# A change to a kernel

A Trainium2 kernel in raw Bass. Each change is traced through the code before it is run; then its result is given, and at the end why.

## The inputs

From the reference program:

~~~python
D_MODEL = 1024
BATCH = 1
SEQ = 256
DEPTH = 2
ROPE_THETA = 10000.0
EPS = 1e-6
LN_EPS = 1e-5
MLA_H = 8
MLA_NOPE = 64
MLA_ROPE = 32
MLA_V = 64
Q_LORA = 256
KV_LORA = 128
ATTN_BLOCK = 128
GDN_H = 4
GDN_DK = 128
GDN_DV = 128
CONV_W = 4
GDN_CHUNK = 64
ML_H = 4
ML_DK = 64
ML_DV = 128
ML_CHUNK = 64
SWA_H = 8
SWA_KV = 2
SWA_D = 64
WINDOW = 128
N_EXPERTS = 64
N_GROUPS = 8
TOPK_GROUPS = 4
TOP_K = 8
D_EXPERT = 256
D_SHARED = 256
ROUTED_SCALE = 2.5
DISPATCH_BLOCK = 128
DN_ALPHA = (2 * DEPTH) ** 0.25
DN_BETA = (8 * DEPTH) ** -0.25
EV_SIZES = (Q_LORA, KV_LORA + MLA_ROPE, GDN_H * GDN_DK, GDN_H * GDN_DK, GDN_H * GDN_DV, GDN_H, GDN_H, GDN_H * GDN_DV)
OD_SIZES = (ML_H * ML_DK, ML_H * ML_DK, ML_H * ML_DV, ML_H, ML_H, ML_H * ML_DV, SWA_H * SWA_D, SWA_KV * SWA_D, SWA_KV * SWA_D)
EV_IN = sum(EV_SIZES)
OD_IN = sum(OD_SIZES)
EV_MIX = MLA_H * MLA_V + GDN_H * GDN_DV
OD_MIX = ML_H * ML_DV + SWA_H * SWA_D
kernel_name = "hybrid_mla_gdn_mlstm_swa_moe_deepnorm"
~~~

The reference program's inputs, by name, type and shape:

~~~text
x: float32 [1, 256, 1024]
positions: int32 [1, 256]
ev_w_in: float32 [1, 1024, 2472]
mla_q_norm: float32 [1, 256]
mla_w_qb: float32 [1, 256, 768]
mla_kv_norm: float32 [1, 128]
mla_w_kvb: float32 [1, 128, 1024]
gdn_conv: float32 [1, 4, 1536]
gdn_a_log: float32 [1, 4]
gdn_dt_bias: float32 [1, 4]
gdn_norm: float32 [1, 128]
ev_w_out: float32 [1, 1024, 1024]
od_w_in: float32 [1, 1024, 2312]
mlstm_b_i: float32 [1, 4]
mlstm_b_f: float32 [1, 4]
mlstm_norm: float32 [1, 512]
swa_sinks: float32 [1, 8]
od_w_out: float32 [1, 1024, 1024]
ln1_g: float32 [2, 1024]
ln1_b: float32 [2, 1024]
router_w: float32 [2, 1024, 64]
router_b: float32 [2, 64]
moe_w_gate: float32 [2, 64, 1024, 256]
moe_w_up: float32 [2, 64, 1024, 256]
moe_w_down: float32 [2, 64, 256, 1024]
shared_w_gate: float32 [2, 1024, 256]
shared_w_up: float32 [2, 1024, 256]
shared_w_down: float32 [2, 256, 1024]
ln2_g: float32 [2, 1024]
ln2_b: float32 [2, 1024]
~~~

## The kernel

This version passes the check below. Parts that the changes do not touch are left out, as marked.

~~~python
from contextlib import ExitStack
import numpy as np
import concourse.bass as bass
from concourse import mybir
F32 = mybir.dt.float32
BF16 = mybir.dt.bfloat16
F32R = mybir.dt.float32r
I32 = mybir.dt.int32
ALU = mybir.AluOpType
ACT = mybir.ActivationFunctionType
AX = mybir.AxisListType
P = 128
D = 1024
S = 256
NT = S // P
KD = D // P
HALF = KD // 2
BANK = 512
N_EXP = 64
# ... lines 20 to 35 left out
SHARED_UP, SHARED_DOWN = 3, 4
# ... lines 37 to 118 left out
    k.psum = ctx.enter_context(nc.psum_tensor("psum", [P, 8, BANK], F32))
# ... lines 120 to 170 left out
EXPERT_SEMAPHORES = dict(
    experts="router gu0a gu0b gu1a gu1b dn0 dn1 dn_norm dn_tokens",
    moe="mixed variance1 root1 normed1 tables shared_w shared_wd xT_psum xT dve x_high parts logits scores selected places "
            "table_sb table_dram "
            "table_back shared_up shared_h shared_silu shared_hT_psum shared_hT "
            "match early_match early_gather early_xsel match_bf quad_gates slot_gates gates_read silu h up up_half gather_a gather_b xsel_a xsel_b turned turned_sb "
            "gates matchT half_combined match_turned high_a high_b low_a low_b "
            "down_a down_b combined "
# ... lines 179 to 199 left out
def output_and_experts(nc, k, d, layer, x, s, border, chunks, mixer, out=None, fetch_next=None):
# ... lines 201 to 206 left out
        end += -(-size // 32) * 32
        assert end <= SHARED_OFFSET
        return at(name, shape, dt, place)
    w1 = named(**layer_norm_tiles(lambda n, sh: sb(f"mix_{n}", sh), at("mix_resid", [P, NT, D], F32, RESID_OFFSET)))
    w = named(**layer_norm_tiles(sb, at("resid", [P, NT, D], F32, RESID_OFFSET)))
    x_low = at("x_low", [P, NT, KD, P], F32R, RESID_OFFSET)
    x_high = sb("x_high", [P, NT, KD, P], F32R)
    match = sb("match", [P, NT, 8, CAPACITY], F32R)
    match_bf = sb("match_bf", [P, 8, NT, CAPACITY], BF16)
    quad_gates = sb("quad_gates", [P, NT, 8, 3], BF16)
    xsel = sb("x_selected", [P, KD, 8 * SLOTS])
    shared_w = mixer.shared_w if layer else at("shared_weights", [P, 2, KD, FE], F32, SHARED_OFFSET - 8 * KF * D)
    high = at("out_high", [P, D], F32R, SHARED_OFFSET)
    low = at("out_low", [P, D], F32R, SHARED_OFFSET + 4 * D)
    matchT = at("matchT", [P, 4, P], F32R, SHARED_OFFSET + 8 * D)
    shared_wd = k.mixT[:].rearrange("p (j c) t -> p j (c t)", j=KF)
    silu = sb("silu", [P, FE])
    h = sb("h", [P, FE])
    slot_gate = sb("slot_gate", [P, 4])
    hT = at("hT", [P, KF * P], F32, end)
    score = sb("score", [P, NT, N_EXP])
    biased = sb("biased", [P, NT, N_EXP])
    top8 = sb("top8", [P, NT * GROUPS, 8])
    gscore = sb("group_score", [P, NT, GROUPS])
    ranked = sb("ranked_groups", [P, NT, GROUPS])
    cap = sb("group_cap", [P, NT, GROUPS])
    best8 = sb("best8", [P, NT, 8])
    taken = sb("taken", [P, NT, N_EXP])
    sel = sb("sel", [P, NT, N_EXP])
    sel_bf = sb("sel_bf", [P, NT, N_EXP], BF16)
    gsum = sb("gsum", [P, NT])
    ginv = sb("ginv", [P, NT])
    gate = sb("gate", [P, NT, N_EXP])
    gate_parts = sb("gate_parts", [P, NT, N_EXP, 3], BF16)
    place = sb("place", [P, NT, N_EXP])
    sh = sb("shared_h", [P, NT, FE])
    ssilu = sb("shared_silu", [P, NT, FE])
    shT = sb("shared_hT", [P, NT, KF, P])
    count = sb("expert_tokens", [MAX_OVER, NT, N_EXP])
    over1 = sb("over_32", [MAX_OVER, NT, N_EXP])
    over2 = sb("over_64", [MAX_OVER, NT, N_EXP])
    c1 = sb("extra", [MAX_OVER, N_EXP])
    c2 = sb("earlier_expert", [MAX_OVER, N_EXP])
    c3 = sb("extra_before", [MAX_OVER, N_EXP])
    table = sb("table", [MAX_OVER, 4])
    table_i = sb("table_i", [MAX_OVER, 4], I32)
    back_i = at("back_i", [P, MAX_OVER, 4], I32, SHARED_OFFSET + 15 * D)
    back = at("back", [P, MAX_OVER, 4], F32, SHARED_OFFSET + 13 * D)
    shifted = at("shifted", [P, NT, 2], F32, SHARED_OFFSET + 14 * D)
    third_down = [k.ln[:], k.x[:]]
    up_ps, last_ps = k.psum[:, 6, :], k.psum[:, 7, :]
    gather_bank = (4, 5, 7, 4, 5, 7, 4, 5)
    first_bank = (6, 4, 5, 7)
    shared_bank = (1, 5)
    def peeled(q, quad):
        return isinstance(q, int) and q == quad
    def turn_bank(early):
        return 7 if early else 6
    def filled(kk):
        return xsel[:, kk, :].rearrange("p (e t s) -> p t e s", e=8, t=NT)
    def gathered(kk):
        return k.psum[:, gather_bank[kk], :].rearrange("p (t e s) -> p t e s", t=NT, e=8)
    gu = [[x.gu0a, x.gu0b], [x.gu1a, x.gu1b]]
    def up_view(par, e, kk):
        half = k.w_up[2 * par + kk // HALF][:].rearrange("p a k f -> p (a k f)")
        return half.rearrange("p (e a k f) -> p e a k f", e=2, a=2, k=HALF)[:, e, :, kk % HALF, :]
    def pe_up(par, i, landed, taken=None, by_tiles=False):
        for kk in range(KD):
            if kk % HALF == 0:
                nc.tensor.wait_ge(gu[par][kk // HALF], landed)
            if by_tiles and kk % 2 == 0:
                nc.tensor.wait_ge((s.xsel_a, s.xsel_b)[kk // 2 % 2], 2 * (kk // 4) + 2)
            if taken is not None and kk == KD - 2:
                nc.tensor.wait_ge(s.xsel_a, taken)
            if taken is not None and kk == KD - 1:
                nc.tensor.wait_ge(s.xsel_b, taken)
            for e in range(2):
                own = (2 * i + e) * SLOTS
                last = nc.tensor.matmul(k.psum[e * SLOTS:(e + 1) * SLOTS, 6, :], xsel[:, kk, own:own + SLOTS],
                                        up_view(par, e, kk), start=kk == 0, stop=kk == KD - 1)
# ... lines 287 to 296 stand in the diff
                cols = slice(t * 8 * CAPACITY, (t + 1) * 8 * CAPACITY)
                for part in (x_high, x_low):
                    last = nc.tensor.matmul(k.psum[:, gather_bank[kk], cols], part[:, t, kk, :],
                                            match[:, t].rearrange("p e s -> p (e s)"), start=part is x_high, stop=part is x_low)
            last.then_inc((s.gather_a, s.gather_b)[kk % 2], 1)
    def first_gathered(j):
        return k.psum[:, first_bank[j], :].rearrange("p (c e s) -> p c e s", c=2, e=8)
    def first_filled(j, t):
        return xsel[:, 2 * j:2 * j + 2, :].rearrange("p c (e t s) -> p c t e s", e=8, t=NT)[:, :, t]
    def pe_first_gather(t, j):
        for c in range(2):
            cols = slice(c * 8 * CAPACITY, (c + 1) * 8 * CAPACITY)
            for part in (x_high, x_low):
                last = nc.tensor.matmul(k.psum[:, first_bank[j], cols], part[:, t, 2 * j + c, :],
                                        match[:, t].rearrange("p e s -> p (e s)"), start=part is x_high, stop=part is x_low)
        return last
    def pe_gather_two(bank):
        for c in range(4):
            for t in range(NT):
                cols = slice(c * P + t * 2 * CAPACITY, c * P + (t + 1) * 2 * CAPACITY)
                for part in (x_high, x_low):
                    last = nc.tensor.matmul(k.psum[:, bank, cols], part[:, t, 4 * (bank - 4) + c, :],
                                            match[:, t, 0:2, :].rearrange("p e s -> p (e s)"), start=part is x_high,
                                            stop=part is x_low)
        return last
    def two_filled(first):
        return [xsel[:, first:first + 4, 0:P].rearrange("p c (e t s) -> p c t e s", e=2, t=NT)[:, :, t] for t in range(NT)]
    def two_gathered(bank):
        return [k.psum[:, bank, :].rearrange("p (c t e s) -> p c t e s", c=4, t=NT, e=2)[:, :, t] for t in range(NT)]
    def pe_slot_gates(pairs=4):
        for j in range(pairs):
            for e in range(2):
                for t in range(NT):
                    own = (e * NT + t) * CAPACITY
                    last = nc.tensor.matmul(k.psum[own:own + CAPACITY, 7, 3 * j:3 * j + 3], match_bf[:, 2 * j + e, t, :],
                                            quad_gates[:, t, 2 * j + e, :], start=True, stop=True)
        return last
    def pe_turn(early=False):
        for j in range(KF):
            last = nc.tensor.transpose(k.psum[:, turn_bank(early), j * P:(j + 1) * P], h[:, j * P:(j + 1) * P], k.ident[:])
        return last
    def pe_turn_match(pairs=4):
        for i in range(pairs):
            last = nc.tensor.matmul(k.psum[:, 5, i * P:(i + 1) * P], match_bf[:, 2 * i:2 * i + 2].rearrange("p e t s -> p (e t s)"),
                                    k.ident_bf[:], start=True, stop=True)
        return last
    def pe_combine(i, step, begin=False, done=None):
        for o in (high, low):
            for t in range(NT):
                for half in range(2):
                    e = half if step == 0 else 1 - half
                    rows = slice((e * NT + t) * CAPACITY, (e * NT + t + 1) * CAPACITY)
                    last = nc.tensor.matmul(k.psum[:, 2 * t + half, :], matchT[rows, i, :], o[rows, half * BANK:(half + 1) * BANK],
                                            start=begin and step == 0 and o is high, stop=True, skip_group_check=True)
                    if done is not None and o is low:
                        last.then_inc(done, 1)
        return last
    def pe_last_combine(half, step):
        for o in (high, low):
            for t in range(NT):
                e = t if step == 0 else 1 - t
                rows = slice((e * NT + t) * CAPACITY, (e * NT + t + 1) * CAPACITY)
                last = nc.tensor.matmul(k.psum[:, 2 * t + half, :], matchT[rows, 3, :], o[rows, half * BANK:(half + 1) * BANK],
                                        start=False, stop=True, skip_group_check=True)
        return last
    def pe_down(places, half, bank):
        for j in range(KF):
            for e in range(2):
                last = nc.tensor.matmul(k.psum[e * SLOTS:(e + 1) * SLOTS, bank, :], hT[:, j * P + e * SLOTS:j * P + (e + 1) * SLOTS],
                                        places[e][:, j, half * BANK:(half + 1) * BANK],
                                        start=j == 0, stop=j == KF - 1)
        return last
    def flat(ap):
        return ap.rearrange("p a b -> p (a b)")
    dn = [x.dn0, x.dn1]
    def sync(sp):
        mixer.sync(sp)
        mixer.over(sp)
        if layer == 0:
            sp.dma_start(shared_w[:].rearrange("p a k f -> p (a k f)"), d.shared_up[layer]).then_inc(s.shared_w, 16)
# ... lines 377 to 408 left out
        with sp.If(n_over > 0):
            sp.wait_ge(s.combined, PAIRS)
            with sp.Fori(0, (n_over + 1) // 2) as i:
                experts = [sp.value_load(k.over_dram[bass.ds(2 * i + j, 1), 0:1], min_val=0,
                                         max_val=N_EXP - 1) for j in range(2)]
                sp.wait_ge(s.combined, i + PAIRS + 2)
# ... lines 415 to 426 left out
    def tensor(pe):
# ... lines 428 to 430 left out
        for t in range(NT):
            mixer.mixed_tile(pe, t)
            for half in range(2):
                output_product(nc, k, t, half, chunks, begin=False).then_inc(s.mixed, 1)
# ... lines 435 to 446 left out
                                        start=kk == 0, stop=kk == KD - 1)
            last.then_inc(s.logits, 1)
        def shared_up(t, rows):
            for kk in rows:
                last = nc.tensor.matmul(k.psum[:, shared_bank[t], :], k.xT[:, kk, t * P:(t + 1) * P], shared_w[:, :, kk, :],
                                        start=kk == 0, stop=kk == KD - 1)
            return last
        def places(t):
            pe.wait_ge(s.selected, t + 1)
            nc.tensor.matmul(k.psum[:, 3 * t, N_EXP:2 * N_EXP], k.before_bf[:], sel_bf[:, t, :], start=True, stop=True
                             ).then_inc(s.places, 1)
        pe.wait_ge(x.router, 32)
        turn_x(0)
        logits(0)
        pe.wait_ge(s.shared_w, 16)
        shared_up(0, range(0, 2))
        turn_x(1)
        logits(1)
        places(0)
        shared_up(0, range(2, 4))
        pe.wait_ge(s.parts, 1)
        pe.wait_ge(s.early_match, 1)
        for j in range(4):
            pe_first_gather(0, j).then_inc(s.early_gather, 1)
        places(1)
        nc.tensor.matmul(k.psum[0:MAX_OVER, 0, 2 * N_EXP:(2 + NT) * N_EXP], k.ones_bf[:, 0:MAX_OVER],
                         sel_bf[:].rearrange("p t e -> p (t e)"), start=True, stop=True).then_inc(s.places, 1)
        shared_up(0, range(4, 5))
        pe.wait_ge(s.parts, NT)
        pe.wait_ge(s.match, 1)
        for j in range(4):
            pe.wait_ge(s.early_xsel, j + 1)
            pe_first_gather(1, j).then_inc((s.gather_a, s.gather_b)[j % 2], 2)
        def shared_down(t, half):
            for j in range(KF):
                nc.tensor.matmul(k.psum[:, 2 * t + half, :], shT[:, t, j, :], shared_wd[:, j, half * BANK:(half + 1) * BANK],
                                 start=False, stop=True, skip_group_check=True)
        def first_two_pairs():
            pe_up(0, 0, 16, by_tiles=True).then_inc(s.up, 1)
            pe.wait_ge(s.quad_gates, 1)
            pe.wait_ge(s.match_bf, 1)
            pe_slot_gates().then_inc(s.slot_gates, 1)
            shared_up(0, range(5, KD)).then_inc(s.shared_up, 1)
            pe.wait_ge(s.h, 1)
            pe_turn(early=True).then_inc(s.turned, 1)
            pe_up(1, 1, 16).then_inc(s.up, 1)
            pe_turn_match().then_inc(s.match_turned, 1)
            pe.wait_ge(s.turned_sb, 1)
            pe.wait_ge(dn[0], 16)
            pe_down(k.w_down[0:2], 0, 4).then_inc(s.down_a, 1)
            pe_down(k.w_down[0:2], 1, 7).then_inc(s.down_b, 1)
            pe.wait_ge(s.shared_h, 1)
            pe.wait_ge(s.h, 2)
            pe.wait_ge(s.matchT, 1)
            pe.wait_ge(s.low_a, 1)
            pe.wait_ge(s.low_b, 1)
            pe_combine(0, 0, begin=True).then_inc(s.half_combined, 1)
            pe_turn(early=True).then_inc(s.turned, 1)
            pe.wait_ge(s.half_combined, 1)
            pe_combine(0, 1).then_inc(s.combined, 1)
            pe.wait_ge(s.turned_sb, 2)
            pe.wait_ge(dn[1], 16)
            pe_down(k.w_down[2:4], 0, 4).then_inc(s.down_a, 1)
            pe_down(k.w_down[2:4], 1, 7).then_inc(s.down_b, 1)
        def shared_turn():
            pe.wait_ge(s.shared_h, NT)
            for t in range(NT):
                for j in range(KF):
                    last = nc.tensor.transpose(k.psum[:, 5, (t * KF + j) * P:(t * KF + j + 1) * P], sh[:, t, j * P:(j + 1) * P],
                                               k.ident[:])
            last.then_inc(s.shared_hT_psum, 1)
        def pair(q, i, first=False, final=False):
            p, par = 4 * q + i, i % 2
            slots, turn = (2 * par, 2 * par + 1), 2 * q + i // 2
            if i == 0:
                pe.wait_ge(s.xsel_a, 4 * q + 3)
                pe.wait_ge(s.xsel_b, 4 * q + 3)
            if peeled(q, SHARED_UP) and i == 1:
                pe.wait_ge(s.matchT, q + 1)
                shared_up(1, range(KD)).then_inc(s.shared_up, 1)
            if peeled(q, SHARED_UP) and i == 2:
                shared_turn()
            if peeled(q, SHARED_UP) and i == 3:
                pe.wait_ge(s.shared_hT, 1)
                pe.wait_ge(s.shared_wd, 16)
            if peeled(q, SHARED_DOWN):
                shared_down(i // 2, i % 2)
            pe.wait_ge(s.h, p)
            pe_up(par, i, 16 * (turn + 1), 4 * q + 4 if i == 0 else None).then_inc(s.up, 1)
            pe.wait_ge(s.low_a, p)
# ... lines 537 to 554 stand in the diff
                pe.wait_ge(x.dn_norm, 16)
                pe.wait_ge(x.dn_tokens, 16)
            else:
                down_places = [k.w_down[slot] for slot in slots]
                pe.wait_ge(dn[par], 16 * (turn + 1) if par else 16 * turn)
            if i == 3 and not final:
                pe.wait_ge(s.xsel_a, 4 * q + 8)
                pe.wait_ge(s.gates_read, q + 2)
            pe_down(down_places, 0, 4).then_inc(s.down_a, 1)
            pe_down(down_places, 1, 7).then_inc(s.down_b, 1)
        first_two_pairs()
        for i in range(2, 4):
            pair(0, i, first=True)
        with pe.Fori(1, SHARED_UP) as q:
            for i in range(4):
                pair(q, i)
        for q in (SHARED_UP, SHARED_DOWN):
            for i in range(4):
                pair(q, i)
        with pe.Fori(SHARED_DOWN + 1, QUADS - 1) as q:
            for i in range(4):
                pair(q, i)
        for i in range(3):
            pair(QUADS - 1, i, final=True)
        pe.wait_ge(s.table_back, 16)
        n_over = pe.value_load(k.over_dram[0:1, 2:3], min_val=0, max_val=MAX_OVER)
        pair(QUADS - 1, 3, final=True)
        pe.wait_ge(s.low_a, PAIRS)
        with pe.If(n_over < 1):
            for half in range(2):
                if half:
                    pe.wait_ge(s.low_b, PAIRS)
                pe_last_combine(half, 0).then_inc(s.half_combined, 1)
                pe.wait_ge(s.half_combined, PAIRS + half)
                pe_last_combine(half, 1).then_inc(s.y_ready, NT)
        with pe.If(n_over > 0):
            pe.wait_ge(s.low_b, PAIRS)
            pe_combine(3, 0).then_inc(s.half_combined, 1)
            pe.wait_ge(s.half_combined, PAIRS)
            pe_combine(3, 1).then_inc(s.combined, 2)
            nc.tensor.transpose(k.psum[:, 6, 0:P], k.ident[:], k.ident[:]).then_inc(s.combined, 1)
            with pe.Fori(0, (n_over + 1) // 2) as i:
                pe.wait_ge(s.match_bf, 2 * i + QUADS + 2)
                pe_slot_gates(1)
                pe_gather_two(4)
                pe_gather_two(5).then_inc(s.gather_a, 1)
                pe.wait_ge(s.xsel_a, i + 4 * QUADS + 1)
                pe.wait_ge(s.xsel_b, i + 4 * QUADS + 1)
                pe.wait_ge(gu[1][0], 96 * i + 16 * (PAIRS // 2) + 96)
                pe_up(1, 0, 16 * (PAIRS // 2)).then_inc(s.up, 1)
                pe.wait_ge(s.h, i + PAIRS + 1)
                pe_turn(early=True)
                pe_turn_match(1).then_inc(s.turned, 1)
                pe.wait_ge(s.turned_sb, 2 * i + PAIRS + 2)
                pe_down(k.w_down[2:4], 0, 4)
                pe_down(k.w_down[2:4], 1, 7).then_inc(s.down_b, 1)
                pe.wait_ge(s.low_a, 2 * i + PAIRS + 2)
                pe_combine(0, 0).then_inc(s.half_combined, 1)
                pe.wait_ge(s.half_combined, i + PAIRS + 1)
                pe_combine(0, 1).then_inc(s.combined, 1)
            nc.tensor.transpose(k.psum[:, 6, 0:P], k.ident[:], k.ident[:]).then_inc(s.y_ready, 2 * NT)
    def scalar(act):
        mixer.scalar(act)
        act.wait_ge(s.eps, 1)
        nc.scalar.activation(w1.early[:], w1.ln_eps[:], ACT.Sqrt)
        def root1(t):
            act.wait_ge(s.variance1, t + 1)
            nc.scalar.activation(w1.root[:, t:t + 1], w1.meanvar[:, t, 1:2], ACT.Sqrt,
                                 bias=w1.ln_eps[:, 0:1]).then_inc(s.root1, 1)
        def take_xT(t):
            for b in range(2):
                act.wait_ge(s.xT_psum, 2 * t + b + 1)
                nc.scalar.copy(k.xT[:, 4 * b:4 * b + 4, t * P:(t + 1) * P],
                               k.psum[:, 4 + b, :].rearrange("p (c n) -> p c n", c=4)).then_inc(s.xT, 1)
        def high_part(t):
            act.wait_ge(s.normed1, t + 1)
            nc.scalar.copy(x_high[:, t].rearrange("p k c -> p (k c)"), k.x[:, t, :]).then_inc(s.x_high, 1)
        def scores(t):
            act.wait_ge(s.logits, t + 1)
            nc.scalar.activation(score[:, t, :], k.psum[:, 3 * t, 0:N_EXP], ACT.Sigmoid).then_inc(s.scores, 1)
        root1(0)
        high_part(0)
        take_xT(0)
        root1(1)
        nc.scalar.activation(w1.early[:], w1.ln_eps[:], ACT.Sigmoid)
        scores(0)
        take_xT(1)
        high_part(1)
        scores(1)
        nc.scalar.activation(w1.early[:], w1.ln_eps[:], ACT.Silu)
        def shared_silu(t):
            act.wait_ge(s.shared_up, t + 1)
            nc.scalar.activation(ssilu[:, t, :], k.psum[:, shared_bank[t], 0:FE], ACT.Silu).then_inc(s.shared_silu, 1)
        def take_selected(taken):
            for c in range(KD // 2):
                act.wait_ge(s.gather_a, taken + c + 1)
                nc.scalar.copy(filled(2 * c), gathered(2 * c)).then_inc(s.xsel_a, 1)
        for j in range(4):
            act.wait_ge(s.early_gather, j + 1)
            nc.scalar.copy(first_filled(j, 0), first_gathered(j)).then_inc(s.early_xsel, 1)
        for j in (0, 2):
            act.wait_ge(s.gather_a, j + 2)
            nc.scalar.copy(first_filled(j, 1), first_gathered(j)).then_inc(s.xsel_a, 2)
        def take_silu(p):
            act.wait_ge(s.up, p + 1)
            nc.scalar.activation(silu[:], up_ps[:, 0:FE], ACT.Silu).then_inc(s.silu, 1)
        def take_turned(p, early=False):
            act.wait_ge(s.turned, p + 1)
            nc.scalar.copy(hT[:], k.psum[:, turn_bank(early), 0:FE]).then_inc(s.turned_sb, 1)
        def take_match(q):
            act.wait_ge(s.match_turned, q + 1)
            nc.scalar.copy(matchT[:].rearrange("p i n -> p (i n)"), k.psum[:, 5, :]).then_inc(s.matchT, 1)
        def take_high(p):
            act.wait_ge(s.down_a, p + 1)
            nc.scalar.copy(high[:, 0:BANK], k.psum[:, 4, :]).then_inc(s.high_a, 1)
            act.wait_ge(s.down_b, p + 1)
            nc.scalar.copy(high[:, BANK:], last_ps).then_inc(s.high_b, 1)
        def pair(q, i, final=False):
            p = 4 * q + i
            if peeled(q, SHARED_UP) and i == 1:
                shared_silu(1)
            take_silu(p)
            if i == 3 and not final:
# ... lines 678 to 683 stand in the diff
        shared_silu(0)
        take_turned(0, early=True)
        take_silu(1)
        take_match(0)
        take_high(0)
        act.wait_ge(s.table_sb, 1)
        act.dma_start(k.over_dram, table_i[:]).then_inc(s.table_dram, 16)
        take_turned(1, early=True)
        take_high(1)
        act.wait_ge(s.table_dram, 16)
        act.dma_start(back_i[:].rearrange("p b c -> p (b c)"),
                      k.over_dram.rearrange("b c -> (b c)").unsqueeze(0).to_broadcast([P, MAX_OVER * 4])
                      ).then_inc(s.table_back, 16)
        for i in (2, 3):
            pair(0, i)
        with act.Fori(1, SHARED_UP) as q:
            for i in range(4):
                pair(q, i)
        for q in (SHARED_UP, SHARED_DOWN):
            for i in range(4):
                pair(q, i)
        with act.Fori(SHARED_DOWN + 1, QUADS - 1) as q:
            for i in range(4):
                pair(q, i)
        for i in range(4):
            pair(QUADS - 1, i, final=True)
        act.wait_ge(s.table_back, 16)
        n_over = act.value_load(k.over_dram[0:1, 2:3], min_val=0, max_val=MAX_OVER)
        with act.If(n_over > 0):
            with act.Fori(0, (n_over + 1) // 2) as i:
                act.wait_ge(s.gather_a, i + 4 * QUADS + 1)
                for to, of in zip(two_filled(0), two_gathered(4)):
                    last = nc.scalar.copy(to, of)
                last.then_inc(s.xsel_a, 1)
                act.wait_ge(s.up, i + PAIRS + 1)
                nc.scalar.activation(silu[:], up_ps[:, 0:FE], ACT.Silu).then_inc(s.silu, 1)
                act.wait_ge(s.turned, i + PAIRS + 1)
                nc.scalar.copy(hT[:], last_ps[:, 0:FE]).then_inc(s.turned_sb, 1)
                nc.scalar.copy(matchT[:, 0, :], k.psum[:, 5, 0:P]).then_inc(s.turned_sb, 1)
                act.wait_ge(s.down_b, i + PAIRS + 1)
                nc.scalar.copy(high[:, 0:BANK], k.psum[:, 4, :]).then_inc(s.high_a, 1)
                nc.scalar.copy(high[:, BANK:], last_ps).then_inc(s.high_a, 1)
        if layer == 0:
            act.wait_ge(border.cleared, 1)
        nc.scalar.activation(w.early[:], w.ln_eps[:], ACT.Sqrt)
        last_root(act, 0)
        if out is not None:
            act.wait_ge(s.resid1, 2)
            scrap = xsel[:, 0:2, :].rearrange("p a b -> p (a b)")
            nc.scalar.activation(scrap, w.resid[:, 1, :], ACT.Identity, accum_out=w.total[:]).then_inc(s.act_ln, 1)
            act.wait_ge(s.act_ln, 1)
            nc.scalar.activation(w.off_mean[:], w.total[:], ACT.Copy, scale=-1.0 / D).then_inc(s.centred1, 1)
            act.wait_ge(s.centred1, 1)
            nc.scalar.activation(scrap, w.resid[:, 1, :], ACT.Square, bias=w.off_mean[:, 0:1], accum_out=w.squares[:]
                                 ).then_inc(s.act_ln, 1)
            act.wait_ge(s.act_ln, 2)
            nc.scalar.activation(w.root[:, 1:2], w.squares[:], ACT.Sqrt, scale=1.0 / D, bias=w.ln_eps[:, 0:1]).then_inc(s.root, 1)
            act.wait_ge(s.normed, 3)
            act.dma_start(out[P:, BANK:], k.x[:, 1, BANK:]).then_inc(s.stored, 16)
    def last_root(act, t):
        act.wait_ge(s.variance, t + 1)
        nc.scalar.activation(w.root[:, t:t + 1], w.meanvar[:, t, 1:2], ACT.Sqrt, bias=w.ln_eps[:, 0:1]).then_inc(s.root, 1)
    def gpsimd(pool):
        mixer.gpsimd(pool)
        def gates_of(q):
            nc.gpsimd.tensor_copy(quad_gates[:], gate_parts[:, :, bass.ds(8 * q, 8), :]).then_inc(s.quad_gates, 1)
        pool.wait_ge(s.gates, 1)
        gates_of(0)
        with pool.Fori(1, QUADS) as q:
            pool.wait_ge(s.slot_gates, q)
            gates_of(q)
        if layer == 0:
            border.clear_mixer()
            pool.engine_nop().then_inc(border.cleared, 1)
    def vector(dve):
        mixer.vector(dve, Chain(dve, mixer.vec))
        if layer:
            dve.wait_ge(border.cleared, 2)
        step = Chain(dve, s.dve)
        step(nc.vector.memset(w.ln_eps[:], LN_EPS))
# ... lines 764 to 792 left out
        def select(t):
# ... lines 794 to 802 left out
            step(nc.vector.match_replace(taken[:, t, :], best8[:, t, :], biased[:, t, :], TAKEN))
            nc.vector.tensor_tensor(sel_bf[:, t, :], biased[:, t, :], taken[:, t, :], ALU.not_equal).then_inc(s.selected, 1)
            step(nc.vector.tensor_tensor(sel[:, t, :], biased[:, t, :], taken[:, t, :], ALU.not_equal))
# ... lines 806 to 809 left out
        def first_match(t, done):
            nc.vector.tensor_tensor(match[:, t], over(k.slot_no[:], 1, 8), over(place[:, t, 0:8], 2, CAPACITY),
                                    ALU.is_equal).then_inc(done, 1)
        dve.wait_ge(x.router, 32)
        group_heads(0)
        select(0)
        low_part(1)
        place_of(0)
        first_match(0, s.early_match)
        group_heads(1)
        select(1)
        place_of(1)
        first_match(1, s.match)
        def match_matrix(q):
            slot = over(over(k.slot_no[:], 1, 8), 1, NT)
            places = over(place[:, :, 0:8] if q is None else place[:, :, bass.ds(8 * q, 8)], 3, CAPACITY)
            if q is not None:
                nc.vector.tensor_tensor(match[:], slot, places, ALU.is_equal).then_inc(s.match, 1)
            nc.vector.tensor_tensor(match_bf[:].rearrange("p e t s -> p t e s"), slot, places, ALU.is_equal).then_inc(s.match_bf, 1)
        def take_selected(taken, c):
            dve.wait_ge(s.gather_b, taken + c + 1)
            nc.vector.tensor_copy(filled(2 * c + 1), gathered(2 * c + 1)).then_inc(s.xsel_b, 1)
        def read_slot_gates():
            nc.vector.tensor_reduce(slot_gate[:], k.psum[:, 7, 0:12].rearrange("p (j c) -> p j c", j=4), AX.X,
                                    ALU.add).then_inc(s.gates_read, 1)
        def first_selected(j):
            dve.wait_ge(s.gather_b, j + 1)
            nc.vector.tensor_copy(first_filled(j, 1), first_gathered(j)).then_inc(s.xsel_b, 2)
        step(nc.vector.tensor_tensor(gate[:], score[:], sel[:], ALU.mult))
        step(nc.vector.tensor_reduce(gsum[:], gate[:], AX.X, ALU.add))
        step(nc.vector.reciprocal(ginv[:], gsum[:]))
        first_selected(1)
        for t in range(NT):
            step(nc.vector.tensor_scalar(gate[:, t, :], gate[:, t, :], ginv[:, t:t + 1], ROUTED_SCALE, ALU.mult, ALU.mult))
        first_selected(3)
        step(nc.vector.tensor_copy(gate_parts[:, :, :, 0], gate[:]))
        step(nc.vector.tensor_tensor(gate[:], gate[:], gate_parts[:, :, :, 0], ALU.subtract))
        step(nc.vector.tensor_copy(gate_parts[:, :, :, 1], gate[:]))
        step(nc.vector.tensor_tensor(gate[:], gate[:], gate_parts[:, :, :, 1], ALU.subtract))
        nc.vector.tensor_copy(gate_parts[:, :, :, 2], gate[:]).then_inc(s.gates, 1)
        match_matrix(None)
        dve.wait_ge(s.slot_gates, 1)
        read_slot_gates()
        def overflow_table():
            dve.wait_ge(s.places, NT + 1)
            step(nc.vector.tensor_copy(flat(count[:]), k.psum[0:MAX_OVER, 0, 2 * N_EXP:(2 + NT) * N_EXP]))
            step(nc.vector.tensor_scalar(over1[:], count[:], CAPACITY + 0.5, None, ALU.is_gt))
            for n in range(2, P // CAPACITY):
                step(nc.vector.tensor_scalar(over2[:], count[:], n * CAPACITY + 0.5, None, ALU.is_gt))
                step(nc.vector.tensor_tensor(over1[:], over1[:], over2[:], ALU.add))
            step(nc.vector.tensor_tensor(c1[:], over1[:, 0, :], over1[:, 1, :], ALU.max))
            step(nc.vector.memset(c2[:], 0.0))
            step(nc.vector.tensor_tensor_scan(c3[:], c1[:], c2[:], 0.0, ALU.add, ALU.add))
            step(nc.vector.tensor_copy(table[:, 2:3], c3[:, N_EXP - 1:N_EXP]))
            step(nc.vector.tensor_scalar(c2[:], c3[:], k.pass_no[:, 0:1], None, ALU.is_le))
            step(nc.vector.tensor_reduce(table[:, 0:1], c2[:], AX.X, ALU.add))
            step(nc.vector.tensor_tensor(c1[:], c1[:], c2[:], ALU.mult))
            step(nc.vector.tensor_reduce(table[:, 1:2], c1[:], AX.X, ALU.add))
            step(nc.vector.tensor_tensor(table[:, 1:2], k.pass_no[:, 0:1], table[:, 1:2], ALU.subtract))
            step(nc.vector.tensor_scalar(table[:, 1:2], table[:, 1:2], 1.0, float(CAPACITY), ALU.add, ALU.mult))
            step(nc.vector.tensor_scalar(table[:, 3:4], table[:, 0:1], N_EXP - 0.5, 4.0 * S, ALU.is_gt, ALU.mult))
            step(nc.vector.tensor_tensor(table[:, 1:2], table[:, 1:2], table[:, 3:4], ALU.add))
            step(nc.vector.tensor_scalar(table[:, 0:1], table[:, 0:1], N_EXP - 1.0, None, ALU.min))
            nc.vector.tensor_copy(table_i[:], table[:]).then_inc(s.table_sb, 1)
        def gated_h(q, i):
            dve.wait_ge(s.silu, 4 * q + i + 1)
            if i == 0:
                dve.wait_ge(s.gates_read, q + 1)
            nc.vector.scalar_tensor_tensor(h[:], silu[:], slot_gate[:, i:i + 1], up_ps[:, FE:2 * FE], ALU.mult,
                                           ALU.mult).then_inc(s.h, 1)
        def take_low(p):
            dve.wait_ge(s.high_a, p + 1)
            nc.vector.tensor_tensor(low[:, 0:BANK], k.psum[:, 4, :], high[:, 0:BANK], ALU.subtract).then_inc(s.low_a, 1)
            dve.wait_ge(s.high_b, p + 1)
            nc.vector.tensor_tensor(low[:, BANK:], last_ps, high[:, BANK:], ALU.subtract).then_inc(s.low_b, 1)
        def pair(q, i, final=False):
            p = 4 * q + i
            if peeled(q, SHARED_UP) and i == 1:
                shared_h(1)
            if peeled(q, SHARED_UP) and i == 2:
# ... lines 890 to 896 stand in the diff
                for c in range(KD // 2):
                    take_selected(4 * (q + 1), c)
                dve.wait_ge(s.slot_gates, q + 2)
                dve.wait_ge(s.h, p + 1)
                read_slot_gates()
            take_low(p)
        gated_h(0, 0)
        shared_h(0)
        overflow_table()
# ... lines 906 to 911 stand in the diff
            for i in range(4):
                pair(q, i)
        for q in (SHARED_UP, SHARED_DOWN):
            for i in range(4):
                pair(q, i)
        with dve.Fori(SHARED_DOWN + 1, QUADS - 1) as q:
            for i in range(4):
                pair(q, i)
        dve.wait_ge(s.down_b, 3)
        for t in range(NT):
            step(nc.vector.tensor_tensor(k.x[:, t, :], x_high[:, t].rearrange("p k c -> p (k c)"),
                                         x_low[:, t].rearrange("p k c -> p (k c)"), ALU.add))
        for i in range(4):
            pair(QUADS - 1, i, final=True)
        dve.wait_ge(s.table_back, 16)
        n_over = dve.value_load(k.over_dram[0:1, 2:3], min_val=0, max_val=MAX_OVER)
        with dve.If(n_over > 0):
            nc.vector.tensor_copy(back[:], back_i[:]).then_inc(s.gates, 1)
            dve.wait_ge(s.gates, 2)
            dve.wait_ge(s.combined, PAIRS + 1)
            slot = over(k.slot_no[:], 1, NT)
            with dve.Fori(0, (n_over + 1) // 2) as i:
                experts = [dve.value_load(k.over_dram[bass.ds(2 * i + j, 1), 0:1], min_val=0,
                                          max_val=N_EXP - 1) for j in range(2)]
                dve.wait_ge(s.combined, i + PAIRS + 2)
                for j, e in enumerate(experts):
                    nc.vector.tensor_scalar(shifted[:, :, j], place[:, :, bass.ds(e, 1)].rearrange("p t o -> p (t o)"),
                                            back[:, bass.ds(2 * i + j, 1), 1], None, ALU.subtract
                                            ).then_inc(s.match, 1)
                    dve.wait_ge(s.match, 4 * i + 2 * j + QUADS + 1)
                    nc.vector.tensor_tensor(match_bf[:, j], slot, over(shifted[:, :, j], 2, CAPACITY), ALU.is_equal)
                    nc.vector.tensor_tensor(match[:, :, j, :], slot, over(shifted[:, :, j], 2, CAPACITY),
                                            ALU.is_equal).then_inc(s.match, 1)
                    dve.wait_ge(s.match, 4 * i + 2 * j + QUADS + 2)
                    nc.vector.tensor_copy(quad_gates[:, :, j, :], gate_parts[:, :, bass.ds(e, 1), :].rearrange("p t o c -> p t (o c)")
                                          ).then_inc(s.match_bf, 1)
                dve.wait_ge(s.gather_a, i + 4 * QUADS + 1)
                nc.vector.tensor_reduce(slot_gate[:, 0:1], k.psum[:, 7, 0:3], AX.X, ALU.add).then_inc(s.gates_read, 1)
                for to, of in zip(two_filled(4), two_gathered(5)):
                    last = nc.vector.tensor_copy(to, of)
                last.then_inc(s.xsel_b, 1)
                dve.wait_ge(s.silu, i + PAIRS + 1)
                dve.wait_ge(s.gates_read, i + QUADS + 1)
                nc.vector.scalar_tensor_tensor(h[:], silu[:], slot_gate[:, 0:1], up_ps[:, FE:2 * FE], ALU.mult,
                                               ALU.mult).then_inc(s.h, 1)
                dve.wait_ge(s.high_a, 2 * i + PAIRS + 2)
                nc.vector.tensor_tensor(low[:, 0:BANK], k.psum[:, 4, :], high[:, 0:BANK], ALU.subtract).then_inc(s.low_a, 1)
                nc.vector.tensor_tensor(low[:, BANK:], last_ps, high[:, BANK:], ALU.subtract).then_inc(s.low_a, 1)
        dve.wait_ge(s.tables, 32)
        for half in range(2):
            dve.wait_ge(s.y_ready, NT * (half + 1))
            step(residual(nc, k, w, 0, half))
            step(statistics(nc, dve, step, w, 0, half))
        nc.vector.bn_aggr(w.meanvar[:, 0, :], w.bn[:, 0, :, :]).then_inc(s.variance, 1)
        dve.wait_ge(s.variance, 1)
        def residual1():
            for half in range(2):
                dve.wait_ge(s.y_ready, NT * (half + 1))
                residual(nc, k, w, 1, half).then_inc(s.resid1, 1)
        if out is not None:
            residual1()
        step(gain_centred(nc, k, w, 0, w.meanvar[:, 0, 0:1], ALU.subtract))
        dve.wait_ge(s.root, 1)
        step(nc.vector.reciprocal(w.rstd[:, 0:1], w.root[:, 0:1]))
        scale_shifted(nc, k, w, 0).then_inc(s.normed, 1)
        if out is None:
            for half in range(2):
                dve.wait_ge(s.y_ready, NT * (half + 1))
                step(residual(nc, k, w, 1, half))
                step(statistics(nc, dve, step, w, 1, half))
            nc.vector.bn_aggr(w.meanvar[:, 1, :], w.bn[:, 1, :, :]).then_inc(s.variance, 1)
            dve.wait_ge(s.variance, 2)
            step(gain_centred(nc, k, w, 1, w.meanvar[:, 1, 0:1], ALU.subtract))
        else:
            dve.wait_ge(s.act_ln, 2)
            step(gain_centred(nc, k, w, 1, w.off_mean[:, 0:1], ALU.add))
        dve.wait_ge(s.root, 2)
        step(nc.vector.reciprocal(w.rstd[:, 1:2], w.root[:, 1:2]))
        if out is None:
            scale_shifted(nc, k, w, 1).then_inc(s.normed, 1)
# ... lines 992 to 1022 left out
    for kk in range(KD):
# ... lines 1024 to 1233 left out
    bank = lambda b: k.psum[:, b, :]
# ... lines 1235 to 1379 left out
        for kk in range(KD):
# ... lines 1381 to 1804 left out
def output_product(nc, k, t, half, chunks, begin):
    for c in chunks:
        last = nc.tensor.matmul(k.psum[:, 2 * t + half, :], k.mixT[:, c, t * P:(t + 1) * P], columns_of(k, 2 + half)[:, c, :],
                                start=begin and c == chunks[0], stop=True, skip_group_check=True)
# ... lines 1809 to 1884 left out
    bank = lambda b: k.psum[:, b, :]
# ... lines 1886 to 2252 left out
~~~

## The check

Each version is built for the chip and then run in the instruction-level simulator with its race detector on. The run must end, and the outputs must be finite and agree with the reference within bounds. A version can fail by a data race, a semaphore race, a deadlock, NaN or inf, wrong values, a read of memory that it has not written, or a refusal by the build. The simulator fills memory that was never written with NaN and refuses most reads of bytes that still belong to an earlier tile. The race detector takes semaphore waits and drains, with what follows from them, as order. Queue order serves between TensorE's matmuls and transposes, except in the row-tile case below; on another engine it does not order a compute instruction's write after an earlier compute instruction's read, whatever the distance. It also counts as data races, when nothing orders them, two engines on one PSUM bank and 32-partition quadrant, reads included; two matmuls from different row tiles of one tiling mode into one bank and quadrant; and two Pool instructions in which different Q7 cores both read or both write the same 16 partitions, the cores being counted from each operand's start partition. A wait on an engine's compute instruction covers its earlier compute instructions. Most reads of SBUF or PSUM bytes last written under another tensor's name are refused, padding included.

## Change 1, to the kernel above

~~~diff
--- before.py
+++ after.py
@@ -287,10 +287,10 @@
             if kk == HALF - 1:
                 last.then_inc(s.up_half, 1)
         return last
-    def pe_gather(taken, matched):
+    def pe_gather(taken, matched, chunks):
         pe_wait = nc.tensor.wait_ge
         pe_wait(s.match, matched)
-        for kk in range(KD):
+        for kk in chunks:
             if kk >= 3:
                 pe_wait((s.xsel_a, s.xsel_b)[(kk - 3) % 2], taken + (kk - 3) // 2 + 1)
             for t in range(NT):
@@ -537,18 +537,20 @@
             pe.wait_ge(s.low_b, p)
             pe.wait_ge(s.matchT, q + 1 if i else q)
             if i == 3 and not final:
-                pe_gather(4 * (q + 1), q + 2)
+                pe_gather(4 * (q + 1), q + 2, [kk for kk in range(KD) if kk != 1])
                 pe.wait_ge(s.quad_gates, q + 2)
                 pe.wait_ge(s.match_bf, q + 2)
                 pe.wait_ge(s.xsel_b, 4 * q + 7)
                 pe_slot_gates().then_inc(s.slot_gates, 1)
             pe_combine((i - 1) % 4, 0).then_inc(s.half_combined, 1)
+            if i == 0:
+                pe_turn_match().then_inc(s.match_turned, 1)
+            if i == 2 and not final:
+                pe_gather(4 * (q + 1), q + 2, [1])
             pe.wait_ge(s.h, p + 1)
             pe_turn().then_inc(s.turned, 1)
             pe.wait_ge(s.half_combined, p)
             pe_combine((i - 1) % 4, 1).then_inc(s.combined, 1)
-            if i == 0:
-                pe_turn_match().then_inc(s.match_turned, 1)
             pe.wait_ge(s.turned_sb, p + 1)
             if first and i == 2:
                 down_places = third_down
@@ -678,6 +680,7 @@
                 take_selected(4 * (q + 1))
             take_turned(p)
             if i == 0:
+                act.wait_ge(s.combined, p)
                 take_match(q)
             take_high(p)
         take_silu(0)
@@ -890,7 +893,7 @@
                 dve.wait_ge(s.shared_hT_psum, 1)
                 nc.vector.tensor_copy(shT[:].rearrange("p t j c -> p (t j c)"), k.psum[:, 5, :]).then_inc(s.shared_hT, 1)
             gated_h(q, i)
-            if i == 2 and not final:
+            if i == 1 and not final:
                 dve.wait_ge(s.match_turned, q + 1)
                 match_matrix(q + 1)
             if i == 3 and not final:
@@ -906,6 +909,8 @@
         gated_h(0, 1)
         take_low(0)
         take_low(1)
+        dve.wait_ge(s.match_turned, 1)
+        match_matrix(1)
         for i in range(2, 4):
             pair(0, i)
         with dve.Fori(1, SHARED_UP) as q:
~~~

### Trace

1. The hunks in order.
 - `pe_gather` takes a `chunks` list; banks come from `gather_bank = (4, 5, 7, 4, 5, 7, 4, 5)`.
 - Tensor `pair`: at i == 3 chunk 1 is dropped, and at i == 2 it is gathered alone into bank 5. `pe_turn_match` (bank 5, `match_turned`) moves ahead of `pe_turn` and the second combine.
 - Scalar `pair`: `act.wait_ge(s.combined, p)` is added before `take_match` (bank 5 to `matchT`).
 - Vector `pair`: `match_matrix(q + 1)` (`match`, `match_bf`) moves from i == 2 to i == 1.
 - Vector prologue: `match_matrix(1)` is added, because pairs 0 and 1 of quad 0 are not run by `pair`.

2. Do the match counts still hold? `first_match(1, s.match)` gives 1 and `match_matrix(1)` gives 2. The i == 2 gather at q = 0 asks `q + 2` = 2. At q = 3 it asks 5, met by `match_matrix(4)` at i == 1. At q = 6 it asks 8, from `match_matrix(7)`; q = 7 is final and skips both. `match_bf` starts at 1 from `match_matrix(None)` and follows the same count.

3. Is `match` overwritten while still read? `match_matrix(q + 1)` waits `match_turned >= q + 1`, issued at i == 0 of quad q, after the i == 3 gather of quad q - 1. The wait on that TensorE instruction covers earlier ones, including `pe_slot_gates` and `pe_turn_match` reading `match_bf`. For `match_matrix(1)`, count 1 comes after `pe_first_gather(1, j)`. This closes.

4. Can `matchT` be replaced too early? At i == 0 both combines still use the old column 3. Pair p brings `combined` to p: 1 in `first_two_pairs`, 4 at p = 4, 28 at p = 28. The new `act.wait_ge(s.combined, p)` therefore follows the second combine. Deadlock is the other question: PE needs `half_combined` (its own) and then issues that combine; it waits for `turned_sb` only afterwards. ScalarE runs `take_turned(p)` before its new wait. No cycle forms.

5. Is bank 5 free for the earlier `pe_turn_match`? Its previous readers are the VectorE copies of chunks 1 and 7 and the ScalarE copy of chunk 4. At i == 0, `pe_up` is given `taken` = 4q + 4 and waits both `xsel_a` and `xsel_b` for it. These waits precede the turn, so the bank is drained.

6. Does dropping chunk 1 at i == 3 break a count? `gather_b` still rises four times per quad: chunk 1 first, then 3, 5, 7. Chunk 4 waits `xsel_b >= taken + 1`, VectorE's copy of chunk 1. VectorE makes that copy after `gated_h(q, 3)`, which waits `silu`, hence `pe_up` of pair 3; overwriting `xsel` is ordered after its read.

7. Is bank 5 free at i == 2 for the gather of chunk 1? On an ordinary quad, `take_match` is its last reader and `pe.wait_ge(s.matchT, q + 1 if i else q)` closes that. Quad `SHARED_UP` = 3 also uses bank 5. At i == 1, `shared_up(1, ...)` writes it; its readers finish before `pe.wait_ge(s.shared_h, NT)` in `shared_turn`.

8. At q = 3, i == 2, p = 14, PE runs `shared_turn()`, putting four transposes in `k.psum[:, 5, ...]` and raising `shared_hT_psum`. VectorE answers with `nc.vector.tensor_copy(shT[:]..., k.psum[:, 5, :]).then_inc(s.shared_hT, 1)` at its own i == 2. PE then passes `h >= 14`, `pe_up`, `low_a >= 14`, `low_b >= 14`, `matchT >= 4`, a combine, and the new `pe_gather(16, 5, [1])`, which writes bank 5.

9. Does any of those waits cover the copy? `h >= 14` is `gated_h` of pair 13; `low_a` and `low_b` at 14 are `take_low(13)`. All precede the copy on VectorE. `match >= 5` is now raised at i == 1, also before it. For kk = 1, `pe_gather` has no `xsel` wait. `pe.wait_ge(s.h, p + 1)`, 15, would cover the copy but comes after the gather. `pe.wait_ge(s.shared_hT, 1)` comes only at i == 3. Nothing orders the VectorE read before the TensorE write to the same bytes. The Trainium skill's PSUM page also says two engines on one bank and quadrant collide rather than stall.

10. Remaining places: pairs with q other than 3 have no such reader at i == 2, and `pe_down` uses banks 4 and 7. At the final quad no gather runs. Nothing else opens.

11. The ranking has one fault: the early chunk-1 gather against the `shT` copy in bank 5 at quad 3. On a slow VectorE it would also spoil `shT`, but the missing order exists on every schedule, since the copy merely happening to finish first supplies no semaphore edge. The forecast is a data race.

Verdict before the run: it fails with a data race (chance of passing: 4 in 100).

### Result

The version failed with a data race.

~~~text
PsumBankConflict: PSUM bank conflict (core 0): PE WRITE(psum) and the earlier DVE READ(psum) both use PSUM bank 5, partitions 0-31, and nothing orders them: the earlier instruction is DVE instruction #412 and engine PE is only synchronized with DVE instructions through #411.
Prior Instruction I-7817 : DVE TensorCopy wait:S[moe_shared_hT_psum]>=1 out=[dt.float32@moe0_shared_hT_216_set:[[512, 128], [1, 512]]] in=[dt.float32@psum_set+2560:[[4096, 128], [1, 512]]]  update:S[moe_shared_hT]++1
Current Instruction I-2304 :  PE Matmult wait:S[moe_match]>=5 out=[dt.float32@psum_set+2560:[[4096, 128], [1, 256]]] in=[dt.float32r@moe0_match_187_set:[[512, 128], [1, 256]], dt.float32r@moe0_x_high_186_set+128:[[2048, 128], [1, 128]]] start_tensor_calc=True stop_tensor_calc=False tile_size=(128, 128) tile_position=(0, 0) 
~~~

## Trying a fix

Steps 8 and 9 found it: I-7817, DVE #412, is the `shT` copy from bank 5; I-2304, waiting `moe_match>=5`, is the chunk-1 gather, ordered only through #411. The repair can put `shared_hT >= 1` before that gather, in quad `SHARED_UP` alone, where the copy exists.

~~~diff
--- before.py
+++ after.py
@@ -547,4 +547,6 @@
                 pe_turn_match().then_inc(s.match_turned, 1)
             if i == 2 and not final:
+                if peeled(q, SHARED_UP):
+                    pe.wait_ge(s.shared_hT, 1)
                 pe_gather(4 * (q + 1), q + 2, [1])
             pe.wait_ge(s.h, p + 1)
~~~

`shared_hT` is raised by the copy itself, so the gather's write follows the read. The copy needs only `shared_hT_psum`, raised earlier in the same PE pair, so no cycle forms. No count moves, and the later wait at i == 3 stays true. Bank 5 then has no other reader before chunk 4, which waits for chunk 1's copy. The remaining risk is a second fault hidden behind this one, in the moved match or turn. Chance of passing: 92 in 100.

The patched version passed the check.

The run confirms that the added wait closes the reported conflict and that no further fault shows in the simulator; the patched version was not run on a chip. The patch cures the fault. It keeps every move of change 1 and gives up only the overlap of the chunk-1 gather with the `shT` copy at quad 3. The wait on `shared_hT` left at i == 3 is now redundant. The printed code shows no other place to mend.

## Why change 1 failed

The deciding rule is that two engines on one PSUM bank and quadrant need an order between them. The check states it, and so does the Trainium skill's PSUM page, which says the hardware neither arbitrates nor stalls. A chip is thus exposed to wrong data or an error whenever the accesses overlap. Before change 1 the whole gather stood at i == 3, behind `pe.wait_ge(s.shared_hT, 1)`.

The trace in hindsight. Steps 8 and 9 decided it and hold: they place each of PE's waits on VectorE before the `shT` copy. The patched version keeps the earlier `match_matrix`, the earlier `pe_turn_match` and the new `combined` wait, so its pass agrees, in the simulator, with steps 2 to 6, which closed those. No second fault showed.

To carry over. When a write to PSUM is moved earlier, check in every iteration, the peeled ones included, which accesses by another engine to that bank and quadrant, reads or writes, the write now passes, and whether a wait still orders each of them before it. Here the waits that covered the read came only after the moved write.
